# A change to a kernel

A Trainium2 kernel in raw Bass. Each change is traced through the code before it is run; then its result is given, and at the end why.

## The inputs

From the reference program:

~~~python
D_MODEL = 1024
BATCH = 1
SEQ = 512
DEPTH = 4
DEC_BATCH = 8
DEC_SEQ = 1
PAST_LEN = 512
PAGE_SIZE = 128
N_MIXERS = 3
N_RET_LAYERS = (DEPTH + 2) // 3
N_POOL_LAYERS = (DEPTH + 1) // 3
N_DSA_LAYERS = DEPTH // 3
RET_HEADS = 4
RET_KEY_DIM = D_MODEL // RET_HEADS
RET_VAL_DIM = 2 * RET_KEY_DIM
RET_CHUNK = 128
RET_IN = 2 * RET_HEADS * RET_KEY_DIM + 2 * RET_HEADS * RET_VAL_DIM
POOL_WINDOWS = (2, 4, 8, 16)
POOL_GROUP_DIM = D_MODEL // len(POOL_WINDOWS)
POOL_HIST = max(POOL_WINDOWS) - 1
ATTN_HEADS = 8
ATTN_HEAD_DIM = D_MODEL // ATTN_HEADS
IDX_HEADS = 4
IDX_DIM = 64
IDX_SCALE = (IDX_HEADS ** -0.5) * (IDX_DIM ** -0.5)
TOPK_MAX = 256
DSA_Q_BLOCK = 16
DSA_IN = 3 * D_MODEL + IDX_HEADS * IDX_DIM + IDX_DIM + IDX_HEADS
FFN_DIM = -(-8 * D_MODEL // (3 * 256)) * 256
ROPE_THETA = 10000.0
LN_EPS = 1e-5
DEEPNORM_ALPHA = (2.0 * DEPTH) ** 0.25
DEEPNORM_BETA = (8.0 * DEPTH) ** -0.25
kernel_name = "hybrid_retention_pool_dsa_decoder_step"
def setup_inputs(seed: int = 0) -> dict:
    key = jax.random.key(seed)
    ks = jax.random.split(key, 24)
    n_pages = PAST_LEN // PAGE_SIZE
    n_used = DEC_BATCH * n_pages
    n_phys = n_used + (n_used + 3) // 4
    def nrm(k, shape, scale):
        return jax.random.normal(k, shape, F32) * scale
    hv = RET_HEADS * RET_VAL_DIM
    return {
        "x_prompt": nrm(ks[0], (BATCH, SEQ, D_MODEL), 1.0),
        "x_sample": nrm(ks[1], (DEC_BATCH, DEC_SEQ, D_MODEL), 1.0),
        "state_ret": nrm(ks[2], (N_RET_LAYERS, DEC_BATCH, RET_HEADS, RET_KEY_DIM, RET_VAL_DIM), 0.5),
        "state_pool": nrm(ks[3], (N_POOL_LAYERS, DEC_BATCH, POOL_HIST, D_MODEL), 1.0),
        "cache_k": nrm(ks[4], (N_DSA_LAYERS, n_phys, PAGE_SIZE, ATTN_HEADS, ATTN_HEAD_DIM), 1.0),
        "cache_v": nrm(ks[5], (N_DSA_LAYERS, n_phys, PAGE_SIZE, ATTN_HEADS, ATTN_HEAD_DIM), 1.0),
        "cache_kidx": nrm(ks[6], (N_DSA_LAYERS, n_phys, PAGE_SIZE, IDX_DIM), 1.0),
        "page_table": jax.random.permutation(ks[7], n_phys)[:n_used].reshape(DEC_BATCH, n_pages).astype(jnp.int32),
        "ret_w_in": nrm(ks[8], (N_RET_LAYERS, D_MODEL, RET_IN), D_MODEL ** -0.5),
        "ret_norm_g": 1.0 + nrm(ks[9], (N_RET_LAYERS, hv), 0.02),
        "ret_w_out": nrm(ks[10], (N_RET_LAYERS, hv, D_MODEL), hv ** -0.5 * DEEPNORM_BETA),
        "pool_w_grp": nrm(ks[11], (N_POOL_LAYERS, len(POOL_WINDOWS), POOL_GROUP_DIM, POOL_GROUP_DIM),
                          POOL_GROUP_DIM ** -0.5 * DEEPNORM_BETA),
        "pool_scale": 1.0 + nrm(ks[12], (N_POOL_LAYERS, D_MODEL), 0.02),
        "dsa_w_in": nrm(ks[13], (N_DSA_LAYERS, D_MODEL, DSA_IN), D_MODEL ** -0.5),
        "dsa_w_out": nrm(ks[14], (N_DSA_LAYERS, D_MODEL, D_MODEL), D_MODEL ** -0.5 * DEEPNORM_BETA),
        "ffn_w_in": nrm(ks[15], (DEPTH, D_MODEL, 2 * FFN_DIM), D_MODEL ** -0.5),
        "ffn_w_out": nrm(ks[16], (DEPTH, FFN_DIM, D_MODEL), FFN_DIM ** -0.5 * DEEPNORM_BETA),
        "ln_g": 1.0 + nrm(ks[17], (DEPTH, 2, D_MODEL), 0.02),
        "ln_b": nrm(ks[18], (DEPTH, 2, D_MODEL), 0.02),
    }
def setup_inputs(seed=0):
    import zlib
    import numpy as np
    out = dict(_drawn_inputs(seed))
    spreads = {}
    factors = {'ret_norm_g': 8.0, 'pool_scale': 8.0}
    for name, (base, spread) in spreads.items():
        noise = np.random.default_rng([zlib.crc32(name.encode()), seed]).standard_normal(out[name].shape)
        drawn = base * np.exp(spread * noise) if base else spread * noise
        out[name] = __import__('jax').numpy.asarray(drawn.astype(out[name].dtype))
    for name, factor in factors.items():
        out[name] = (out[name] * factor).astype(out[name].dtype)
    return out
~~~

## The kernel

This version passes the check below. Parts that the changes do not touch are left out, as marked.

~~~python
from contextlib import ExitStack
import numpy as np
import concourse.bass as bass
from concourse import mybir
P = 128
D = 1024
DC = D // P
SEQ = 512
NB = 8
T = SEQ + NB
HALF = T // 2
QT = SEQ // P
# ... lines 13 to 23 left out
PARTS = dict(a=(0, 8), b=(8, 8), c=(16, 6))
# ... lines 25 to 27 left out
SLOT = DC * P
Q = SLOT // 2
RING = 7 * Q
# ... lines 31 to 43 left out
for _l, _kind in enumerate(("ret", "pool", "dsa", "ret")):
# ... lines 45 to 50 left out
    STAGES += [(f"norm{_l}a", 1, 0), (f"first{_l}", 1, 2 * LEAD)]
    for _part, (_, _n) in PARTS.items():
        STAGES += [(f"fast{_l}{_part}", _n - LEAD if _part == "a" else _n, 2), (f"down{_l}{_part}", 1, 8)]
# ... lines 54 to 57 left out
    rope=8, qs=4, qk_lo=2, kn_lo=4, v_lo=5, att_m=4, att_lo=4, sg_n=4, s_new=16, o_bn=5, o_ag=5, o_n=5,
# ... lines 59 to 66 left out
HEAD_START = dict(z_add=8, h_lo=2, sil=1, h_raw=1, d_rope=3, o_lo=1, p_lo=1, pv=1, vv_tp=1)
PER = {
    "start": dict(x_tp=8, xs_tp=8, x_t=16, x_hi=8, x_lo=8, x_in=48, const=16 * 3, pages_in=16, tiny_c=2, carried=0, idr=1, **HEAD_START,
                  w_hi=0, w_lo=0, mm=0, w_in0=0, w_in1=0, w_in2=0, w_in3=0),
    "ret": RET,
    "first": dict(sil=2, h_raw=2, h_hi=2, h_lo=2, ss=4, ss_hi=4, ss_lo=4, t2_hi=1, t2_lo=1),
    "fast": dict(prod=7, snap1=1, snap2=1, snap3=1, c11=1, c12=1, c22=1, t13=1, t2=1, t4=1, g1_hi=1, g1_lo=1, g2_hi=1, g2_lo=1,
                 g3_hi=1, g3_lo=1, sil0=1, sil=1, h_raw=1, h_hi=1, h_lo=1),
# ... lines 75 to 94 left out
SHARED = dict(w_id="p_exp", w_mm="s_mm", w_cp="vv_hi", ki_w="qs", wcol="att", kx_t="att_m", kx_c="att_hi", kx_mm="att_lo", rel="gate_hi", lw="gate_lo",
# ... lines 96 to 99 left out
              sil0="vn_cp", ss_hi="o_hi", t2_hi="q_hi", c11="s_sc", c12="nmx", c22="p_rc", t13="p_n", t2="k_lo", t4="qa_l",
              g1_lo="vv_lo", g2_lo="ks_cp", g3_lo="sc", ss="sv_i", ss_lo="bias", t2_lo="qs_cp")
def kind_of(stage):
    name = "".join(ch for ch in stage if not ch.isdigit())
    if stage == "norm0b":
        return "norm_pool"
    if name.startswith("norm"):
        return "norm"
    if name[:-1] == "fast":
        return "fast"
    if name[:-1] == "down":
        return "down_" + name[-1]
    return name
# ... lines 113 to 120 left out
class Marks:
    def __init__(self, nc, ctx):
# ... lines 123 to 125 left out
        self.first, self.unit0, self.plain0, self.where = {}, {}, {}, {}
        count, unit, plain = dict.fromkeys(names, 0), 0, 0
        for stage, passes, units in STAGES:
            self.first[stage], self.unit0[stage], self.plain0[stage] = dict(count), unit, plain
            self.where[stage] = (passes, units)
            unit += passes * units
            plain += passes * units if kind_of(stage) != "fast" else 0
# ... lines 133 to 136 left out
    def per(self, stage):
        return {SHARED.get(n, n): per for n, per in PER[kind_of(stage)].items()}
    def here(self, stage, i=0):
        per, first = self.per(stage), self.first[stage]
        def at(name, k):
            name = SHARED.get(name, name)
            return self.sem[name], i * per.get(name, 0) + (first[name] + k)
        return at
    def place(self, stage, i, k):
        return RET_PLACE[i, k] if kind_of(stage) == "ret" else i * self.where[stage][1] + k
# ... lines 147 to 152 left out
    def product(self, stage, p, name):
        before = 5 + 7 * (p - 1) if p else 0
        if name in LATE:
            last = p == self.where[stage][0] - 1
            return self.sem["prod"], self.first[stage][SHARED["prod"]] + 5 + 7 * p + LATE.index(name) + (1 if last else 3)
        if name in ("P1", "P2"):
            return self.sem["prod"], self.first[stage][SHARED["prod"]] + before + int(name[1])
        return self.sem["prod"], self.first[stage][SHARED["prod"]] + before + (4 if p else 2) + ("P6", "P5", "P7").index(name) + 1
    def next_unit(self, stage, i, k, ahead):
        names = [s for s, _, u in STAGES if u]
        if kind_of(stage) == "ret":
            place = RET_PLACE[i, k] + ahead
            if place < len(RET_UNITS):
                return (stage, *RET_UNITS[place])
            stage, i, k = names[names.index(stage) + 1], 0, place - len(RET_UNITS)
        else:
            k = k + ahead
        passes, units = self.where[stage]
        while k >= units and kind_of(stage) != "ret":
            if i == passes - 1:
                at = names.index(stage) + 1
                if at == len(names):
                    return None
                k -= units
                stage, i = names[at], 0
                passes, units = self.where[stage]
            else:
                k -= units
                i = i + 1
        return stage, i, k
LATE = ("P4", "P3")
BLOCK = dict(P1=0, P2=1, P5=2, P7=3, P6=4, P4=5, P3=6)
POOL_OPS = [9, 20, 33, 41]
SC_AT = [0, 0, 2 * P, 5 * P]
BIAS_AT = [0, P, 3 * P, 6 * P]
def sums(stage):
    return "sums" + stage[3:]
LAG = 3
EARLY = 4
def last_unit(stage):
    layer = int(stage[4:-1])
    if stage[-1] == "b":
        return f"down{layer}c", 0, 7
    return {0: ("ret0", RH - 1, 19), 2: ("proj2", 0, 7), 3: ("ret3", RH - 1, 19)}.get(layer)
def prompt_halves():
    return [slice(0, HALF), slice(HALF, T)]
ATT_AT = [0, 512, 896, 1152]
VT_BANK, AT_BANK, O_BANK, SF_BANK = [6, 7, 4, 5, 4], [4, 5, 6, 7], [5, 4, 5, 4, 6], [5, 4]
OT_BANK = [5, 4, 5, 4, 7]
def spread_bank(i, b):
    return b - 4 if i == RH - 1 and b >= 4 else 7
def trunk(nc, A, O):
    with ExitStack() as ctx:
        marks = Marks(nc, ctx)
        S = marks.sem
        V, C, G, M = nc.vector, nc.scalar, nc.gpsimd, nc.tensor
        def sb(name, shape, dt=F32):
            return ctx.enter_context(nc.sbuf_tensor(name, shape, dt))
        x = sb("x", [P, DC, T])
        x_h = sb("x_h", [P, DC, T], F32R)
        x_l = sb("x_l", [P, DC, T], F32R)
        w_raw = sb("w_raw", [P, 4, SLOT])
        w_h = sb("w_h", [P, RING], F32R)
        w_l = sb("w_l", [P, RING], F32R)
        rr = sb("rr", [P, 14560], F32R)
        wf = sb("wf", [P, 11936])
        rtab = sb("rtab", [P, 2, T])
        ident = sb("ident", [P, P])
        ident_r = sb("ident_r", [P, P], F32R)
        avg = sb("avg", [P, P])
        lncol = sb("lncol", [P, 2, DEPTH * 2 * DC])
        headc = sb("headc", [P, 32])
        tiny = sb("tiny", [P, 192])
        pages = sb("pages", [1, NB * PAGES], I32)
        dsx = sb("dsx", [P, 704])
        ps = ctx.enter_context(nc.psum_tensor("ps", [P, 8, 512], F32))
        def view(buf, start, a, b):
            return buf[:, start:start + a * b].rearrange("p (a b) -> p a b", a=a)
        h_h, h_l = view(rr, 0, DC, T), view(rr, DC * T, DC, T)
        s_h, s_l = ([view(rr, at + j * 4 * HALF, 4, HALF) for j in range(3)] + [part[:, 0:4, HALF:T]]
                    for at, part in ((8320, x_h), (11440, x_l)))
        s_f = wf[:, 6240:10400].rearrange("p (s c t) -> p s c t", s=4, c=4)
        tsum = wf[:, 10400:10400 + 3 * Q]
        snaps = wf[:, 0:6 * HALF].rearrange("p (q s t) -> p q s t", q=2, s=3)
        up_t = wf[:, 6 * HALF:10 * HALF].rearrange("p (q t) -> p q t", q=2)
        c11_t = wf[:, 10 * HALF:12 * HALF].rearrange("p (q t) -> p q t", q=2)
        sil, h_raw = view(wf, 4160, 2, T), view(wf, 5200, 2, T)
        sum_s, sum_q = (wf[:, n * T:(n + 1) * T] for n in range(2))
        sq, ln_e = view(wf, 2080, 2, T), view(wf, 2080, DC, T)
        qk_h, qk_l = view(rr, 0, 4, T), view(rr, 2080, 4, T)
        kn_h, kn_l = view(rr, 4160, QT, RK), view(rr, 5184, QT, RK)
        v_h, v_l = view(rr, 6240, QT + 1, RV), view(rr, 8800, QT + 1, RV)
        att_h, att_l = rr[:, 11360:12640], rr[:, 12640:13920]
        gate_h, gate_l = view(rr, 11360, VC, T), view(rr, 4160, VC, T)
        raw, q_f, k_f, sg = view(wf, 0, 4, T), view(wf, 2080, 2, T), view(wf, 3120, 2, T), view(wf, 4160, 4, T)
        mask = wf[:, 6240:6752]
        st = wf[:, 6752:10848].rearrange("p (r d e) -> p r d e", r=4, d=KC)
        sf = view(wf, 10900, KC, RV)
# ... lines 251 to 263 left out
        hist, inv, tail = wf[:, 6240:7264], wf[:, 7264:7328], wf[:, 7328:8352]
        win = [view(wf, 8352, 2, SEQ), view(wf, 9376, 2, SEQ)]
        dd, ysc = view(wf, 10400, 2, T), view(wf, 4160, 2, T)
        d_h, d_l = view(rr, 0, DC, T), view(rr, DC * T, DC, T)
        w_now, w_was = (rr[:, 2 * DC * T + n * P:2 * DC * T + (n + 1) * P] for n in range(2))
        d_raw, d_f, d_t = view(wf, 0, 2, T), view(wf, 1040, 2, T), wf[:, 2080:2600]
        rl = view(wf, 2600, 2, SEQ)
        turned = [view(wf, 1040 + n * 2 * T, 2, T) for n in range(2)]
        kn, vn = view(wf, 2600, QT, P), view(wf, 3112, QT, P)
        pe_ = view(wf, 3624, 2, SEQ)
        dtab, itab = view(wf, 6240, 2, T), view(wf, 7280, 2, T)
        bias, sc = wf[:, 8320:9600], wf[:, 9600:10752]
        rotm, roti, causal = wf[:, 10752:10880], wf[:, 10880:11008], wf[:, 11008:11136]
        kvs = wf[:, 11136:11392].rearrange("p (w d) -> p w d", w=2)
        qs_d, ks_d, vs_d = (wf[:, 11392 + 64 * n:11456 + 64 * n].rearrange("p (h b) -> p h b", h=AH) for n in range(3))
        qi_h, qi_l = view(rr, 8320, 2, T), view(rr, 9360, 2, T)
        ki_h, ki_l = rr[:, 10400:10920], rr[:, 10920:11440]
        q_h, q_l = view(rr, 0, AH, T), view(rr, AH * T, AH, T)
        qa_h, qa_l, ka_h, ka_l = (rr[:, 8320 + n * T:8840 + n * T] for n in range(4))
        va_h, va_l = view(rr, 10400, QT, P), view(rr, 10912, QT, P)
        p_h, p_l = view(rr, 11424, 2, SEQ), view(rr, 12448, 2, SEQ)
        o_h, o_l = q_h, q_l
        kix_n, kix_s = view(wf, 3624, QT, ID), wf[0:NB, 3880:3944]
        qi_d, ki_d = view(wf, 11584, 2, NB), wf[:, 11600:11608]
# ... lines 288 to 290 left out
        kix = view(wf, 4160, NB * PAGES, ID)
        kiT = rtab[:].rearrange("p a t -> p (a t)")[:, 0:2 * SEQ].rearrange("p (a t) -> p a t", a=2)
        scs, rel = wf[0:NB, 7280:7793], wf[0:32, 7796:8309]
# ... lines 294 to 299 left out
        idx_u, row, part = (wf[0:NB, 4660 + P * n:4660 + P * (n + 1)] for n in range(3))
        far, far_new, rows = wf[0:NB, 5044:5172], wf[0:NB, 5172:5173], wf[:, 5174:5182]
        sp_, sm, pz = wf[:, 5184:5248], wf[0:64, 5250:5379], wf[:, 5380:5956]
        picked = [rtab[:].rearrange("p a t -> p (a t)")[:, 0:D]] + [
            wf[:, a:a + D] for a in (9600, 0, 1024, 2048, 3072, 6240, 8320)]
        om, pick_h, pick_b = wf[0:64, 0:D], wf[0:64, 11816:11824], wf[0:64, 11824:11832]
        prod, dg, osum = wf[:, 11608:11672], wf[0:64, 11672:11736], view(wf, 11736, NB, AH)
        smc = wf[0:64, 11880:11884]
        xin, xin_s = view(wf, 0, QT, D), wf[:, 4096:5120]
        yout, yout_s = view(wf, 6240, QT, D), wf[:, 0:1024]
# ... lines 310 to 312 left out
        def weights(stage, i, k):
            layer = int("".join(ch for ch in stage if ch.isdigit()))
            kind = kind_of(stage)
# ... lines 316 to 325 left out
            if kind in ("first", "fast"):
                w = A["ffn_w_in"][layer].rearrange("(c p) n -> p c n", p=P)
                tile = k // 2 if kind == "first" else PARTS[stage[-1]][0] + (LEAD if stage[-1] == "a" else 0) + i
                return w[:, :, (k % 2) * F + tile * P:(k % 2) * F + (tile + 1) * P]
            if kind in ("down_a", "down_b", "down_c"):
                w = A["ffn_w_out"][layer].rearrange("(c p) n -> p c n", p=P)
                at, cs = PARTS[stage[-1]]
                return w[:, at:at + cs, k * P:(k + 1) * P]
# ... lines 334 to 348 left out
        def columns(stage, i, k):
            kind = kind_of(stage)
            kc = {"ret": DC if k < 12 else VC, "first": DC, "fast": DC, "down_a": 8, "down_b": 8, "down_c": 6,
# ... lines 352 to 355 left out
        def unit_mark(name, stage, i, k):
            return S[name], marks.plain(stage, i, k) + 1
        def load(sp, stage, i, k):
            src = weights(stage, i, k)
            n = slot_of(stage, i, k)
            dst = w_raw[:, n, 0:src.shape[1] * src.shape[2]].rearrange("p (c n) -> p c n", c=src.shape[1])
            sp.dma_start(dst, src).then_inc(S[f"w_in{n}"], 16)
        def landed(stage, k, n, m):
            if (kind_of(stage), k) == ("idx", 2):
                return w_raw[:, n, 0:DC * ID].rearrange("p (c n) -> p c n", c=DC).unsqueeze(2).broadcast_to([P, DC, 2, ID])
            return w_raw[:, n, 0:m]
        def whole(stage, k, ap):
            return ap.rearrange("p (c two n) -> p c two n", c=DC, two=2) if (kind_of(stage), k) == ("idx", 2) else ap
        def half_of(w, n):
            return w[:, (n % 2) * SLOT:(n % 2 + 1) * SLOT]
        def arrived(stage, i, k):
            return S[f"w_in{slot_of(stage, i, k)}"], (marks.unit(stage, i, k) // 4 + 1) * 16
        def split_hi(act, stage, i, k):
            n, m = slot_of(stage, i, k), columns(stage, i, k)
            act.wait_ge(*arrived(stage, i, k))
            C.activation(whole(stage, k, half_of(w_h, n)[:, 0:m]), landed(stage, k, n, m), ACT.Copy).then_inc(S["w_hi"], 1)
        def split_lo(dve, stage, i, k):
            n, m = slot_of(stage, i, k), columns(stage, i, k)
            dve.wait_ge(*unit_mark("w_hi", stage, i, k))
            V.tensor_tensor(whole(stage, k, half_of(w_l, n)[:, 0:m]), landed(stage, k, n, m),
                            whole(stage, k, half_of(w_h, n)[:, 0:m].bitcast(F32)),
                            ALU.subtract).then_inc(S["w_lo"], 1)
        def split_next(which, eng, stage, i, k):
            then = marks.next_unit(stage, i, k, 2)
            if then and kind_of(then[0]) != "fast":
                if which is split_hi:
                    eng.wait_ge(*unit_mark("mm", stage, i, k))
                which(eng, *then)
        def multiply(pe, stage, i, k, rhs_h, rhs_l, cs, part=None):
            n = slot_of(stage, i, k)
            part = part or range(cs)
            if part[0] == 0:
                pe.wait_ge(*unit_mark("w_lo", stage, i, k))
            wh = half_of(w_h, n).rearrange("p (c n) -> p c n", n=P)
            wl = half_of(w_l, n).rearrange("p (c n) -> p c n", n=P)
            for c in part:
                for lhs, rhs, term in ((wh, rhs_h, 0), (wh, rhs_l, 1), (wl, rhs_h, 2)):
                    for b, cols in enumerate(prompt_halves()):
                        mm = M.matmul(ps[:, 2 * (n % 2) + b, 0:HALF], lhs[:, c, :], rhs[:, c, cols],
                                      start=(c == 0 and term == 0), stop=(c == cs - 1 and term == 2))
            if part[-1] == cs - 1:
                mm.then_inc(S["mm"], 1)
        def multiply_half(pe, stage, i, k, rhs_h, rhs_l, cs, b):
            n = slot_of(stage, i, k)
            pe.wait_ge(*unit_mark("w_lo", stage, i, k))
            wh = half_of(w_h, n).rearrange("p (c n) -> p c n", n=P)
            wl = half_of(w_l, n).rearrange("p (c n) -> p c n", n=P)
            cols = prompt_halves()[b]
            for c in range(cs):
                mm = three(ps[:, 2 * (n % 2) + b, 0:HALF], wh[:, c, :], wl[:, c, :], rhs_h[:, c, cols], rhs_l[:, c, cols],
                           c == 0, c == cs - 1)
            if b:
                mm.then_inc(S["mm"], 1)
        def multiply_first(pe, stage, rhs_h, rhs_l):
            at = marks.here(stage)
            pe.wait_ge(*unit_mark("w_lo", stage, 0, 1))
            def chunk(k, c, terms=(0, 1, 2)):
                n = slot_of(stage, 0, k) % 2
                wh = half_of(w_h, n)[:, c * P:(c + 1) * P]
                wl = half_of(w_l, n)[:, c * P:(c + 1) * P]
                for term in terms:
                    lhs, rhs = ((wh, rhs_h), (wl, rhs_h), (wh, rhs_l))[term]
# ... lines 423 to 451 left out
        def _(sp):
# ... lines 453 to 455 left out
            stage0 = next(s for s, _, u in STAGES if u)
# ... lines 457 to 468 left out
            for stage, n, units in STAGES:
                if kind_of(stage) == "ret":
# ... lines 471 to 475 left out
                for i in range(n):
                    at = marks.here(stage, i)
                    for k in range(units):
# ... lines 479 to 481 left out
                        if kind_of(stage) != "fast":
# ... lines 483 to 502 left out
        def _(pool):
# ... lines 504 to 584 left out
            def load_tables(stage):
# ... lines 586 to 591 left out
                pool.dma_start(wf[0:64, 11816:11832], A["picks"]).then_inc(S["pk_in"], 16)
# ... lines 593 to 639 left out
            for stage, n, units in STAGES:
                if kind_of(stage) == "down_c":
# ... lines 642 to 647 left out
                elif kind_of(stage) == "pool":
                    pool_out(stage)
                elif kind_of(stage) == "idx":
                    index_pages(stage)
                    kidx_out(stage)
                elif kind_of(stage) == "kv":
                    kv_out(stage, n)
                elif kind_of(stage) == "past":
                    past(stage)
                elif kind_of(stage) == "proj":
                    table_back(stage)
                elif kind_of(stage) == "ret":
# ... lines 660 to 663 left out
        def _(act):
# ... lines 665 to 667 left out
            def start(stage):
# ... lines 669 to 673 left out
                for k in range(2):
                    split_hi(act, *marks.next_unit(next(s for s, _, u in STAGES if u), 0, 0, k))
            def ret(stage):
# ... lines 677 to 680 left out
                def before_gates(i):
                    at = marks.here(stage, i)
                    def step(k, evacuate=None):
# ... lines 684 to 686 left out
                        split_next(split_hi, act, stage, i, k)
# ... lines 688 to 791 left out
                def project(i):
                    last = i == RH - 1
                    for k in range(12, 20):
# ... lines 795 to 798 left out
                        split_next(split_hi, act, stage, i, k)
# ... lines 800 to 809 left out
            def pooling(stage):
# ... lines 811 to 827 left out
                for g in range(4):
# ... lines 829 to 837 left out
                    split_next(split_hi, act, stage, 0, g)
# ... lines 839 to 843 left out
            def index(stage):
                at = marks.here(stage)
                for k in range(4):
# ... lines 847 to 849 left out
                    split_next(split_hi, act, stage, 0, k)
# ... lines 851 to 864 left out
            def queries(stage):
# ... lines 866 to 892 left out
                for k in range(8):
                    act.wait_ge(*at("d_rope", max(k - 1, 0)))
                    d_copy(at, k, stage, 0, k, k % 2)
                    split_next(split_hi, act, stage, 0, k)
# ... lines 897 to 901 left out
            def attend(stage, n):
                def key_row(g):
# ... lines 904 to 906 left out
                    split_next(split_hi, act, stage, g // 2, 2 * q)
# ... lines 908 to 913 left out
                for g in range(2 * n):
# ... lines 915 to 921 left out
                    split_next(split_hi, act, stage, i, 2 * q + 1)
# ... lines 923 to 957 left out
            def group_hi(stage, p, g):
# ... lines 959 to 962 left out
                if g == 3 and p == 0:
                    e = 4
                C.activation(w_h[:, a * Q:e * Q], src[:, 0:(e - a) * Q], ACT.Copy).then_inc(S[f"g{g}_hi"], 1)
            def lone_hi(before, stage):
                act.wait_ge(*marks.here(stage)("t2", 1))
                C.activation(w_h[:, 4 * Q:5 * Q], tsum[:, 2 * Q:3 * Q], ACT.Copy).then_inc(S["t2_hi"], 1)
            def first(stage):
                at, then = marks.here(stage), "fast" + stage[5:] + "a"
                def sum_hi(j):
                    act.wait_ge(*at("ss", j))
                    C.activation(s_h[j - 1], s_f[:, j - 1], ACT.Copy).then_inc(S["ss_hi"], 1)
                def silu(q):
                    act.wait_ge(*unit_mark("mm", stage, 0, 2 * q))
                    C.activation(halves(sil[:, q]), acc[0], ACT.Silu).then_inc(S["sil"], 1)
                def h_hi(q):
                    act.wait_ge(*at("h_raw", q + 1))
                    C.activation(h_h[:, q:q + 1, :], h_raw[:, q:q + 1], ACT.Copy).then_inc(S["h_hi"], 1)
                silu(0)
                split_next(split_hi, act, stage, 0, 0)
                sum_hi(2)
                split_next(split_hi, act, stage, 0, 1)
                sum_hi(1)
                h_hi(0)
                sum_hi(3)
                lone_hi(stage, then)
                silu(1)
                group_hi(then, 0, 1)
                act.wait_ge(*unit_mark("mm", stage, 0, 3))
                group_hi(then, 0, 3)
                sum_hi(4)
                h_hi(1)
            def fast(stage, n):
                def snap(p, j, name):
                    act.wait_ge(*marks.product(stage, p, name))
                    if p >= 2:
                        act.wait_ge(*marks.here(stage, p)({1: "c11", 2: "c12", 3: "c22"}[j], -1))
                    C.activation(snaps[:, p % 2, j - 1], ps[:, 4 * (p % 2), 0:HALF], ACT.Copy).then_inc(S[f"snap{j}"], 1)
                def silu_late(p):
                    act.wait_ge(*marks.product(stage, p, "P4"))
                    C.activation(sil[:, p % 2, HALF:T], ps[:, 4 * (p % 2), 0:HALF], ACT.Silu).then_inc(S["sil"], 1)
                def h_hi(p):
                    act.wait_ge(*marks.here(stage, p)("h_raw", 1))
                    to = p + (LEAD if stage[-1] == "a" else 0)
                    C.activation(h_h[:, to:to + 1, :], h_raw[:, p % 2:p % 2 + 1], ACT.Copy).then_inc(S["h_hi"], 1)
                for p in range(n):
                    at = marks.here(stage, p)
                    if p:
                        snap(p - 1, 3, "P7")
                        group_hi(stage, p, 3)
                    snap(p, 1, "P1")
                    act.wait_ge(*marks.product(stage, p, "P2"))
                    if p < n - 1:
                        group_hi(stage, p + 1, 1)
                    else:
                        split_hi(act, "down" + stage[4:], 0, 0)
                    if p:
                        silu_late(p - 1)
                    act.wait_ge(*at("c11", 1))
                    act.wait_ge(*at("h_raw", -1))
                    C.activation(sil[:, p % 2, 0:HALF], c11_t[:, p % 2], ACT.Silu).then_inc(S["sil0"], 1)
                    if p:
                        act.wait_ge(*marks.product(stage, p - 1, "P3"))
                    group_hi(stage, p, 2)
                    snap(p, 2, "P6")
                    if p:
                        h_hi(p - 1)
                snap(n - 1, 3, "P7")
                split_hi(act, "down" + stage[4:], 0, 1)
                silu_late(n - 1)
                h_hi(n - 1)
            def down(stage, last):
                at = marks.here(stage)
                then = {"down_a": "b", "down_b": "c"}.get(kind_of(stage))
                then = then and "fast" + stage[4:-1] + then
                for k in range(8):
                    if last and k == 7:
                        square(at, at, k)
                    if k < 6 or not then:
                        split_next(split_hi, act, stage, 0, k)
                    else:
                        act.wait_ge(*unit_mark("mm", stage, 0, k))
                        group_hi(then, 0, 1 if k == 6 else 3)
                    if then and k == 5:
# ... lines 1046 to 1085 left out
            for stage, n, units in STAGES:
                kind = kind_of(stage)
# ... lines 1088 to 1102 left out
                elif kind == "first":
                    first(stage)
                elif kind == "fast":
                    fast(stage, n)
                elif kind in ("down_a", "down_b", "down_c", "proj"):
                    down(stage, kind in ("down_c", "proj"))
# ... lines 1109 to 1113 left out
        def _(dve):
# ... lines 1115 to 1120 left out
            def start(stage):
# ... lines 1122 to 1131 left out
                for k in range(2):
                    split_lo(dve, *marks.next_unit(next(s for s, _, u in STAGES if u), 0, 0, k))
# ... lines 1134 to 1144 left out
            def ret(stage):
# ... lines 1146 to 1148 left out
                def before_gates(i):
# ... lines 1150 to 1157 left out
                        V.tensor_tensor(f, two, cos, ALU.mult).then_inc(S["rope"], 1)
                        dve.wait_ge(*at("rope", 4 * n + 1))
                        V.tensor_tensor(two, two, sin, ALU.mult).then_inc(S["rope"], 1)
                        dve.wait_ge(*at("rope", 4 * n + 2))
                        V.tensor_tensor(f[:, 0], f[:, 0], two[:, 1], ALU.subtract).then_inc(S["rope"], 1)
                        V.tensor_tensor(f[:, 1], f[:, 1], two[:, 0], ALU.add).then_inc(S["rope"], 1)
# ... lines 1164 to 1234 left out
                    def step(k):
                        split_next(split_lo, dve, stage, i, k)
# ... lines 1237 to 1336 left out
                def project(i):
                    last = i == RH - 1
                    for k in range(12, 20):
# ... lines 1340 to 1342 left out
                        if not (last and k == 19):
                            split_next(split_lo, dve, stage, i, k)
# ... lines 1345 to 1350 left out
            def pooling(stage):
# ... lines 1352 to 1358 left out
                def residual(g):
                    if g == 0:
                        dve.wait_ge(*at("pl_tail", 2))
                    split_next(split_lo, dve, stage, 0, g)
# ... lines 1363 to 1423 left out
            def index(stage):
                at = marks.here(stage)
                dve.wait_ge(*at("tab_in", 80))
                for k in range(4):
                    split_next(split_lo, dve, stage, 0, k)
# ... lines 1429 to 1452 left out
            def queries(stage):
# ... lines 1454 to 1491 left out
                for k in range(8):
                    split_next(split_lo, dve, stage, 0, k)
# ... lines 1494 to 1512 left out
            def attend(stage, n):
# ... lines 1514 to 1553 left out
                split_next(split_lo, dve, stage, 0, 0)
                query(0)
                key_row(0)
                for g in range(2 * n):
# ... lines 1558 to 1563 left out
                    split_next(split_lo, dve, stage, i, 2 * q + 1)
# ... lines 1565 to 1594 left out
                    if g < 2 * n - 1:
                        split_next(split_lo, dve, stage, (g + 1) // 2, 2 * ((g + 1) % 2))
# ... lines 1597 to 1655 left out
            def pair_sums(stage, p):
# ... lines 1657 to 1662 left out
                ends = flat[:, n * SLOT:n * SLOT + 4 * Q].rearrange("p (a b) -> p a b", a=4)[:, 0:4:3]
                shared = w_raw[:, n + 1, 0:Q].unsqueeze(1).broadcast_to([P, 2, Q])
                V.tensor_tensor(tsum[:, 0:2 * Q].rearrange("p (a b) -> p a b", a=2), ends, shared, ALU.add
                                ).then_inc(S["t13"], 1)
                dve.wait_ge(*at("t13", 1))
                V.tensor_tensor(tsum[:, 2 * Q:3 * Q], tsum[:, 0:Q], w_raw[:, n + 1, Q:2 * Q], ALU.add).then_inc(S["t2"], 1)
            def whole_sum(stage, p):
                n = slot_of(stage, p, 0)
                dve.wait_ge(*marks.here(stage, p)("t2", 1))
                V.tensor_tensor(w_raw[:, n + 1, 0:Q], tsum[:, 2 * Q:3 * Q], w_raw[:, n, Q:2 * Q], ALU.add
                                ).then_inc(S["t4"], 1)
            def group_lo(stage, p, g):
# ... lines 1675 to 1679 left out
                V.tensor_tensor(w_l[:, a * Q:e * Q], src[:, 0:(e - a) * Q], w_h[:, a * Q:e * Q].bitcast(F32), ALU.subtract
                                ).then_inc(S[f"g{g}_lo"], 1)
            def lone_lo(stage):
                dve.wait_ge(*marks.here(stage)("t2_hi", 1))
                V.tensor_tensor(w_l[:, 4 * Q:5 * Q], tsum[:, 2 * Q:3 * Q], w_h[:, 4 * Q:5 * Q].bitcast(F32), ALU.subtract
# ... lines 1685 to 1689 left out
                                ).then_inc(S["ss_lo"], 1)
            def first(stage):
                at, then = marks.here(stage), "fast" + stage[5:] + "a"
                top, low = slice(0, HALF), slice(HALF, T)
                a11, a12, a21, a22 = x[:, 0:4, top], x[:, 4:8, top], x[:, 0:4, low], x[:, 4:8, low]
                def row_sum(j, one, op, other):
                    V.tensor_tensor(s_f[:, j - 1], one, other, op).then_inc(S["ss"], 1)
                def hidden(q):
                    dve.wait_ge(*at("sil", q + 1))
                    dve.wait_ge(*unit_mark("mm", stage, 0, 2 * q + 1))
                    dve.wait_ge(*at("h_lo", q - 1))
                    V.tensor_tensor(halves(h_raw[:, q]), acc[1], halves(sil[:, q]), ALU.mult).then_inc(S["h_raw"], 1)
                def hidden_lo(q):
                    dve.wait_ge(*at("h_hi", q + 1))
                    V.tensor_tensor(h_l[:, q:q + 1, :], h_raw[:, q:q + 1], h_h[:, q:q + 1, :].bitcast(F32),
                                    ALU.subtract).then_inc(S["h_lo"], 1)
                for name in ("st_out0", "st_out1", "st_out2", "st_out3", "sf_out", "pl_out"):
                    dve.wait_ge(*at(name, 0))
                row_sum(1, a21, ALU.subtract, a22)
                dve.wait_ge(*at("ss", 1))
                row_sum(2, s_f[:, 0], ALU.subtract, a11)
                split_next(split_lo, dve, stage, 0, 0)
                hidden(0)
                row_sum(3, a11, ALU.subtract, a21)
                split_next(split_lo, dve, stage, 0, 1)
                pair_sums(then, 0)
                sum_lo(stage, 2, 1)
                sum_lo(stage, 1, 2)
                lone_lo(stage)
                hidden_lo(0)
                group_lo(then, 0, 1)
                dve.wait_ge(*at("ss", 2))
                row_sum(4, a12, ALU.add, s_f[:, 1])
                sum_lo(stage, 3, 3)
                hidden(1)
                group_lo(then, 0, 3)
                hidden_lo(1)
            def fast(stage, n):
                def late_up(p):
                    dve.wait_ge(*marks.here(stage, p)("snap3", 1))
# ... lines 1730 to 1736 left out
                def hidden(p):
                    at = marks.here(stage, p)
                    for name in ("sil", "sil0", "c22", "c12"):
                        dve.wait_ge(*at(name, 1))
                    dve.wait_ge(*at("h_lo", -1))
                    V.tensor_tensor(h_raw[:, p % 2], up_t[:, p % 2], sil[:, p % 2], ALU.mult).then_inc(S["h_raw"], 1)
                def hidden_lo(p):
                    to = p + (LEAD if stage[-1] == "a" else 0)
                    dve.wait_ge(*marks.here(stage, p)("h_hi", 1))
                    V.tensor_tensor(h_l[:, to:to + 1, :], h_raw[:, p % 2:p % 2 + 1], h_h[:, to:to + 1, :].bitcast(F32),
                                    ALU.subtract).then_inc(S["h_lo"], 1)
                for p in range(n):
# ... lines 1749 to 1756 left out
                    elif stage[-1] == "a":
                        sum_lo("first" + stage[4:-1], 4, 4)
# ... lines 1759 to 1762 left out
                    V.tensor_tensor(c11_t[:, p % 2], ps[:, 4 * (p % 2) + 1, 0:HALF], snaps[:, p % 2, 0], ALU.add
                                    ).then_inc(S["c11"], 1)
# ... lines 1765 to 1767 left out
                    else:
                        split_lo(dve, "down" + stage[4:], 0, 0)
# ... lines 1770 to 1775 left out
                split_lo(dve, "down" + stage[4:], 0, 1)
# ... lines 1777 to 1779 left out
            def down(stage, kind):
# ... lines 1781 to 1783 left out
                for k in range(8):
# ... lines 1785 to 1790 left out
                    if not then:
                        if k < 7:
                            split_next(split_lo, dve, stage, 0, k)
                        dve.wait_ge(*at("z_add", k + 1))
                        add_up(at, k)
                    elif k < 6:
                        split_next(split_lo, dve, stage, 0, k)
# ... lines 1798 to 1803 left out
            def norm(stage):
# ... lines 1805 to 1824 left out
                if last_unit(stage):
                    split_next(split_lo, dve, *last_unit(stage))
# ... lines 1827 to 1859 left out
            for stage, n, units in STAGES:
                kind = kind_of(stage)
# ... lines 1862 to 1875 left out
                elif kind == "first":
                    first(stage)
                elif kind == "fast":
                    fast(stage, n)
                elif kind in ("down_a", "down_b", "down_c", "proj"):
                    down(stage, kind)
# ... lines 1882 to 1884 left out
        def _(pe):
# ... lines 1886 to 1897 left out
            def ret(stage):
# ... lines 1899 to 1906 left out
                def unit(i, k):
# ... lines 1908 to 1912 left out
                    if k < 12:
                        multiply(pe, stage, i, k, x_h, x_l, DC)
                    else:
                        multiply(pe, stage, i, k, gate_h, gate_l, VC)
# ... lines 1917 to 2080 left out
            def pooling(stage):
# ... lines 2082 to 2095 left out
                def wide_window(m, shifts):
# ... lines 2097 to 2099 left out
                    for j in shifts:
                        first = j + j % 2
                        for part in (x_h, x_l):
                            mm = M.matmul(ps[:, 4 + m, first:SEQ], w_was if j else w_now, part[:, c, first - j:SEQ - j],
# ... lines 2104 to 2113 left out
                for g in range(4):
# ... lines 2115 to 2118 left out
                    wh, wl = (half_of(w, slot)[:, 0:512].rearrange("p (c n) -> p c n", c=2) for w in (w_h, w_l))
                    for m in range(2):
                        for b, cols in enumerate(prompt_halves()):
                            for c in range(2):
                                to = slice(m * P, (m + 1) * P)
                                mm = three(ps[:, 2 * m + b, 0:HALF], wh[:, c, to], wl[:, c, to],
# ... lines 2125 to 2130 left out
            def index(stage):
# ... lines 2132 to 2135 left out
                for k in range(4):
                    if k >= 2:
                        pe.wait_ge(*at("d_raw", k - 1))
                        multiply(pe, stage, 0, k, x_h, x_l, DC)
# ... lines 2140 to 2159 left out
            def queries(stage):
# ... lines 2161 to 2207 left out
                for k in range(8):
                    pe.wait_ge(*at("d_raw", k - 1))
                    multiply(pe, stage, 0, k, x_h, x_l, DC)
# ... lines 2211 to 2215 left out
            def attend(stage, n):
                pieces = [(0, range(0, 4)), (0, range(4, 8)), (1, range(0, 2)), (1, range(2, 4))]
                pe.wait_ge(*marks.here(stage)("d_raw", 0))
                for k, part in pieces:
                    multiply(pe, stage, 0, k, x_h, x_l, DC, part)
# ... lines 2221 to 2228 left out
                for g in range(2 * n):
                    i, q = g // 2, g % 2
                    at = marks.here(stage, i)
                    multiply(pe, stage, i, 2 * q + 1, x_h, x_l, DC, range(4, 8))
# ... lines 2233 to 2260 left out
                    for t in range(QT):
                        m = 4 * q + t
                        if g < 2 * n - 1:
                            multiply(pe, stage, (g + 1) // 2, 2 * ((g + 1) % 2) + pieces[t][0], x_h, x_l, DC, pieces[t][1])
# ... lines 2265 to 2315 left out
            def project(stage):
                at = marks.here(stage)
                pe.wait_ge(*at("o_lo", 0))
                for k in range(8):
                    pe.wait_ge(*(at("d_raw", 0) if k < 2 else at("z_add", k - 1)))
                    multiply(pe, stage, 0, k, o_h, o_l, DC)
            def first(stage):
                at = marks.here(stage)
                multiply_first(pe, stage, x_h, x_l)
                for k in range(2, 4):
                    pe.wait_ge(*at(("sil", "h_raw")[k % 2], k // 2))
                    multiply(pe, stage, 0, k, x_h, x_l, DC)
            def fast(stage, n):
                top, low = slice(0, HALF), slice(HALF, T)
                rows = dict(P1=(x_h[:, 0:4, top], x_l[:, 0:4, top]), P2=(x_h[:, 4:8, top], x_l[:, 4:8, top]),
                            P4=(x_h[:, 4:8, low], x_l[:, 4:8, low]),
                            **{name: (s_h[j], s_l[j]) for j, name in enumerate(("P5", "P6", "P7", "P3"))})
                def product(p, name, bank, fresh):
                    hi, lo = rows[name]
                    out = ps[:, 4 * (p % 2) + bank, 0:HALF]
                    for c in range(4):
                        a = BLOCK[name] * Q + c * P
                        wh, wl = w_h[:, a:a + P], w_l[:, a:a + P]
                        M.matmul(out, wh, hi[:, c], start=fresh and c == 0, stop=False, skip_group_check=True)
                        M.matmul(out, wh, lo[:, c], start=False, stop=False, skip_group_check=True)
                        mm = M.matmul(out, wl, hi[:, c], start=False, stop=c == 3, skip_group_check=True)
                    mm.then_inc(S["prod"], 1)
                def late(p):
# ... lines 2344 to 2348 left out
                    if p == 0 and stage[-1] == "a":
                        pe.wait_ge(*marks.here("first" + stage[4:-1])("ss_lo", 4))
                    product(p, "P3", 2, False)
                start = marks.here(stage)
                for p in range(n):
                    at = marks.here(stage, p)
                    if p == 0:
                        pe.wait_ge(*(start("sil", 0) if stage[-1] == "a" else start("z_add", -1)))
                    elif p >= 2:
                        pe.wait_ge(*at("sil", -1))
                    pe.wait_ge(*at("g1_lo", 1))
                    product(p, "P1", 0, True)
                    if p >= 2:
                        pe.wait_ge(*at("c11", -1))
# ... lines 2363 to 2365 left out
                    pe.wait_ge(*at("snap1", 1))
                    if p == 0:
                        if stage[-1] == "a":
                            pe.wait_ge(*marks.here("first" + stage[4:-1])("t2_lo", 1))
                            pe.wait_ge(*marks.here("first" + stage[4:-1])("ss_lo", 3))
                        else:
                            pe.wait_ge(*marks.here("down" + stage[4:-1] + ("a" if stage[-1] == "b" else "b"))("t2_lo", 1))
                    else:
                        pe.wait_ge(*at("g3_lo", 1))
                    product(p, "P6", 0, False)
                    pe.wait_ge(*at("g3_lo", 1))
                    if p == 0:
                        pe.wait_ge(*(start("h_raw", 0) if stage[-1] == "a" else start("z_add", 0)))
                    elif p >= 2:
                        pe.wait_ge(*at("c12", -1))
                    product(p, "P5", 2, True)
                    pe.wait_ge(*at("snap2", 1))
                    product(p, "P7", 0, False)
                late(n - 1)
            def down(stage):
                at, cs = marks.here(stage), PARTS[stage[-1]][1]
                pe.wait_ge(*at("h_raw", -1))
                pe.wait_ge(*at("h_lo", -1))
                multiply(pe, stage, 0, 0, h_h, h_l, cs, range(cs - 1))
                pe.wait_ge(*at("h_lo", 0))
                multiply(pe, stage, 0, 0, h_h, h_l, cs, range(cs - 1, cs))
                for k in range(1, 8):
                    pe.wait_ge(*(at("h_raw", 0) if k < 2 else at("z_add", k - 1)))
                    multiply(pe, stage, 0, k, h_h, h_l, cs)
            def hold(n):
                for _ in range(n):
                    M.matmul(ps[:, 0, 0:2 * P], ident_r[:], ident_r[:].unsqueeze(1).broadcast_to([P, 2, P]),
                             start=True, stop=True)
            def norm(stage, before):
                at = marks.here(stage)
                held = stage not in ("norm0b", "norm3b")
                pe.wait_ge(*at("z_add", -1))
                if held:
                    hold(11)
                pe.wait_ge(*at("sum_s", 0))
                for b, cols in enumerate(prompt_halves()):
                    mm = M.matmul(ps[:, 4 + b, 0:HALF], avg[:], sum_s[:, cols], start=True, stop=True)
                mm.then_inc(S["stat"], 1)
                for n, (total, name) in enumerate(((sum_s, "sum_s"), (sum_q, "sum_q"))):
                    pe.wait_ge(*at(name, 0))
                    for t in range(QT + 1):
                        first = t * P if t < QT else T - P
                        mm = M.matmul(ps[:, 6 + n, STAT_AT + t:STAT_AT + t + 1], total[:, first:first + P], avg[:, 0:1],
# ... lines 2414 to 2418 left out
                for b, cols in enumerate(prompt_halves()):
                    for t in range(QT + 1):
                        a, e = max(t * P, cols.start), min(t * P + P, cols.stop)
                        if a < e:
                            first = t * P if t < QT else T - P
                            mm = M.matmul(ps[:, 6 + b, a - cols.start:e - cols.start], lrs[:, t:t + 1].to_broadcast([P, P]),
                                          ident[:, a - first:e - first], start=True, stop=True)
# ... lines 2426 to 2429 left out
            for stage, n, units in STAGES:
                kind = kind_of(stage)
# ... lines 2432 to 2447 left out
                elif kind == "first":
                    first(stage)
                elif kind == "fast":
                    fast(stage, n)
                elif kind in ("down_a", "down_b", "down_c"):
                    down(stage)
# ... lines 2454 to 2518 left out
~~~

## The check

Each version is built for the chip and then run in the instruction-level simulator with its race detector on. The run must end, and the outputs must be finite and agree with the reference within bounds. A version can fail by a data race, a semaphore race, a deadlock, NaN or inf, wrong values, a read of memory that it has not written, or a refusal by the build. The simulator fills memory that was never written with NaN and refuses most reads of bytes that still belong to an earlier tile.

## Change 1, to the kernel above

~~~diff
--- before.py
+++ after.py
@@ -214,8 +214,10 @@
         w_raw = sb("w_raw", [P, 4, SLOT])
         w_h = sb("w_h", [P, RING], F32R)
         w_l = sb("w_l", [P, RING], F32R)
-        rr = sb("rr", [P, 14560], F32R)
-        wf = sb("wf", [P, 11936])
+        arena = sb("arena", [P, 14560 + 11936])
+        print("ARENA", arena, [n for n in dir(arena) if not n.startswith("_")])
+        rr = nc.alloc_sbuf_tensor_at("rr", [P, 14560 + 11936], F32R, offset=(4160 * 3 + 4096 + 7168) * 4)
+        wf = arena[:, 14560:]
         rtab = sb("rtab", [P, 2, T])
         ident = sb("ident", [P, P])
         ident_r = sb("ident_r", [P, P], F32R)
~~~

### Trace

1. The diff, in order.
- `rr = sb("rr", [P, 14560], F32R)` and `wf = sb("wf", [P, 11936])` go away.
- `arena` arrives as one F32 tensor [P, 26496].
- A host-side `print` lists the attributes of `arena`.
- `rr` becomes a fixed-address F32R tensor [P, 26496] from `nc.alloc_sbuf_tensor_at(..., offset=(4160 * 3 + 4096 + 7168) * 4)`.
- `wf` becomes the slice `arena[:, 14560:]`. No semaphore, bank or loop changes.

2. What does the offset count? `x`, `x_h`, `x_l` are DC*T = 8*520 = 4160 words each, 12480 together. `w_raw` is 4*1024 = 4096. RING is 7*512 = 3584, so `w_h` and `w_l` take 7168. The sum is 23744 words, or 94976 bytes. This equals the start of `arena` if `x` starts at byte 0 with no gap. Each size is a multiple of 32 bytes (16640, 16384, 14336), so ordinary padding adds nothing. 94976 is also a multiple of 4, as the Trainium skill's SBUF page on operand start alignment requires.

3. Do `rr` and `wf` then collide? The largest printed `rr` uses are `att_l` to 13920 and `p_l` = 12448 + 1024 = 13472. `w_was` ends at 2*8*520 + 256 = 8576. All lie below 14560. `wf` word 0 is arena word 14560, and the highest printed `wf` end is `view(wf, 10900, KC, RV)` = 10900 + 2*512 = 11924, inside 11936. With equal bases the two regions are disjoint, exactly as before.

4. Does slicing `wf` still work? It is now an access pattern. `wf[:, 6240:10400].rearrange(...)`, `wf[0:NB, 3880:3944]` and `buf[:, start:start + a * b]` in `view` slice a pattern. The kernel already slices patterns, as in `half_of(w_h, n)[:, 0:m]` and `rhs[:, c, cols]`. Dim 0 still steps one row, now of 26496 words. This closes.

5. Dtypes: `rr` remains F32R, so `h_h`, `s_h`, `qk_h` keep their type, and `.bitcast(F32)` on them is unchanged. `wf` remains F32. No matmul operand changes its type.

6. Space in bytes. Before the arena: 94976. Arena: 26496*4 = 105984. After it: `rtab` 1040, `ident`, `ident_r`, `avg` 384, `lncol` 128, `headc` 32, `tiny` 192, `pages` 32, `dsx` 704, which is 2512 words or 10048 bytes. The total is 211008. The SBUF page gives about 208 KiB usable, 212992. The remainder is about 1,800, as before. This holds only if `rr` reserves no further space; a second 105984 bytes could not fit. Its end, 94976 + 105984 = 200960, coincides with the end of the arena, so an allocator that merely moved its top to the end of `rr` would leave `rtab` where it was.

7. Would a different base matter? If the 16 KiB scratch lay below `x`, `rr` would begin 16384 bytes before the arena, inside the storage of `w_h` and `w_l` (14336 bytes each). The write `C.activation(h_h[:, q:q + 1, :], ...)` would then hit weight halves. The Trainium skill gives the scratch size but does not say where the tensors start, so this is possible, not shown.

8. Who supplies the call? Every other printed tensor comes from `nc.sbuf_tensor` or `nc.psum_tensor` through `ctx.enter_context`. `alloc_sbuf_tensor_at` appears nowhere else in the kernel. It is called with a keyword `offset`, and its result is used directly as a handle. It must exist, accept this signature and permit overlap with the live `arena`. No printed line settles any of these. The `print("ARENA", ...)` immediately before it lists attributes for inspection, which suggests that the allocation interface was still being investigated.

9. Ordering: with equal addresses, every producer and consumer of `rr` and `wf` keeps its waits. `V.tensor_tensor(h_l..., h_raw..., h_h...)` still waits on `h_hi`, and `group_lo` is unaffected. No new race arises from disjoint ranges.

10. Weighing: layout, lengths and types agree under a zero base, leaving no numerical fault in the dataflow. The riskiest new access is `rr` at byte 94976, with overlap handled by an unprinted call. A missing method, an unaccepted argument or a refused overlap would stop the build first; an accepted alias would leave a working kernel. The refusal is the leading failure forecast, though not certain.

Verdict before the run: the build refuses it (chance of passing: 37 in 100).

### Result

The version failed with a data race.

~~~text
RaceCondition: Single-core race (core 0)
WRITE(rr_49) without proper synchronization with prior op READ(w_l) which is PE instruction #142, but this WRITE is only synchronized with PE instructions through #136.
Prior Instruction I-13890 :  PE Matmult out=[dt.float32@ps_set+512:[[4096, 128], [1, 260]]] in=[dt.float32r@x_h_set+260:[[4160, 128], [1, 260]], dt.float32r@w_l_set:[[3584, 128], [1, 128]]] start_tensor_calc=False stop_tensor_calc=False tile_size=(128, 128) tile_position=(0, 0) 
Current Instruction I-2284 : ACT Activation wait:S[rope]>=4 out=[dt.float32r@rr_49_set:[[26496, 128], [1, 1040]]] in=[dt.float32@arena_set+16640:[[26496, 128], [1, 1040]], 0, 1, 0] func=ActivationFunctionType.Copy  update:S[qk_hi]++1
~~~

## Trying a fix

Step 7 found it. `rr_49` columns 0 to 1039, written by ACT, meet `w_l` columns 0 to 127, read by PE: a base near 16384 bytes puts `rr` inside `w_l`. A repair can add that base and tolerate a small unprinted remainder.

~~~diff
--- before.py
+++ after.py
@@ -215,8 +215,8 @@
         w_h = sb("w_h", [P, RING], F32R)
         w_l = sb("w_l", [P, RING], F32R)
-        arena = sb("arena", [P, 14560 + 11936])
+        arena = sb("arena", [P, 14560 + 128 + 11936])
         print("ARENA", arena, [n for n in dir(arena) if not n.startswith("_")])
-        rr = nc.alloc_sbuf_tensor_at("rr", [P, 14560 + 11936], F32R, offset=(4160 * 3 + 4096 + 7168) * 4)
-        wf = arena[:, 14560:]
+        rr = nc.alloc_sbuf_tensor_at("rr", [P, 14560 + 128 + 11936], F32R, offset=16384 + (4160 * 3 + 4096 + 7168 + 128) * 4)
+        wf = arena[:, 14560 + 128:]
         rtab = sb("rtab", [P, 2, T])
         ident = sb("ident", [P, P])
~~~

If the arena starts 0 to 512 bytes above 111360, `rr` at 111872 starts inside it, and its 14560 used columns end before the shifted `wf`. The collision permits bases between 13824 and 18496, so a base outside that band of 512 bytes remains the main risk. The arena grows by 512 bytes of the about 1,800 spare. A check on aliased tensors could still object, but the build already accepted the overlapping allocation. Chance of passing: 66 in 100.

The patched version passed the check.

The patched version passed; it was not run on a chip. The try's "inside `w_l`" is loose: at base 16384 the failing `rr` starts in the last 2048 bytes of `w_h` and then covers all of `w_l`. The run bears out that `rr` no longer overwrites live bytes of another tensor, a cure with no added order. It does not fix the base: `16384` and the 128 spare columns were not tested apart. The patch gives up 512 bytes, and the address stays hand-summed. At base 16384 the declared `rr` runs 512 bytes past `arena`, so its width wants trimming.

## Why change 1 failed

Accesses to shared bytes need ordering where at least one of them is a write, a rule that the checker's report applies. Before the change `rr` and `wf` had storage of their own from `sb`, so no wait between weight reads and `rr` writes was needed. A chip would be harmed too (not run): those addresses hold live weight halves, and the copy overwrites them.

The trace in hindsight. Step 7 asked the right question, "Would a different base matter?", and even placed `rr` inside the storage of `w_h` and `w_l`, then left it as "possible, not shown". Step 10 went on "under a zero base", resting on step 2's "if `x` starts at byte 0", which nothing had established. The printed offset was the signal: it adds only tensor sizes, has no base term, and is compared with no address of `arena`. The reserved 16 KiB, which step 6 used in its space total, had to lie somewhere, and a base other than 0 breaks the exact alias.

Step 8 left the call unsettled and step 10 ranked a refusal first; the build accepted it. Step 9's finding of no new race held only for equal addresses. Step 3's list of the largest `rr` uses misses `s_l`, whose last view from `rr` ends at 11440 + 3 * 1040 = 14560. Its highest printed `wf` end of 11924 is false too: `tsum` ends at 10400 + 3 * 512 = 11936, which still fits. Step 6 says that the end of `rr` coincides with the end of the arena, which also needs a zero base: at a base of 16384 the arena ends at 217344, not 200960. Step 3's finding that `rr` and `wf` are disjoint survives in the failing version: at a base of 16384, `rr` use ends at byte 94976 + 58240 = 153216, and `wf` starts at 169600. In the patched version that 14560 counts: with the arena at 111360, `rr` use ends at 170112, exactly where the shifted `wf` starts.

To carry over. When a tensor is placed at a hand-summed byte offset to alias another, check the allocator's base as well as the sizes, and follow a nonzero base such as the reserved scratch to the neighbour it would hit.
